# A change to a kernel

A Trainium2 kernel in Tile for eight cores. Each change is traced through the code before it is run; then its result is given, and at the end why.

## The inputs

From the reference program:

~~~python
D_MODEL = 1024
BATCH = 1
SEQ = 1024
DEPTH = 1
HEAD_DIM = 64
N_HEADS_A = 8
N_KV_A = 2
GQA_GROUP = N_HEADS_A // N_KV_A
N_HEADS_B = 8
WIDTH_A = N_HEADS_A * HEAD_DIM
WIDTH_B = N_HEADS_B * HEAD_DIM
KV_WIDTH_A = N_KV_A * HEAD_DIM
IN_WIDTH = WIDTH_A + 2 * KV_WIDTH_A + 3 * WIDTH_B
D_FF = 2816
CONV_WIDTH = 3
GRID_W = 64
ROPE_THETA = 10000.0
ROPE_AXIS_DIM = HEAD_DIM // 2
Q_BLOCK = 128
DIL_BLOCK = 64
DILATED_PATTERNS = ((128, 1), (512, 4), (2048, 16))
NORM_EPS = 1e-6
NEG_INF = -1e30
kernel_name = "hybrid_gqa_axialrope_dilated_alibi_convffn"
_drawn_inputs = setup_float32
def setup_float32(seed: int = 0) -> dict:
    key = jax.random.key(0)
    ks = jax.random.split(key, 16)
    f32 = jnp.float32
    def gain(k, n):
        return 1.0 + 0.05 * jax.random.normal(k, (n,), f32)
    return {
        "x": jax.random.normal(ks[0], (BATCH, SEQ, D_MODEL), f32),
        "norm1_g": gain(ks[1], D_MODEL),
        "w_in": jax.random.normal(ks[2], (D_MODEL, IN_WIDTH), f32) * D_MODEL ** -0.5,
        "qa_norm_g": gain(ks[3], HEAD_DIM),
        "ka_norm_g": gain(ks[4], HEAD_DIM),
        "qb_norm_g": gain(ks[5], HEAD_DIM),
        "kb_norm_g": gain(ks[6], HEAD_DIM),
        "outa_norm_g": gain(ks[7], WIDTH_A),
        "outb_norm_g": gain(ks[8], WIDTH_B),
        "w_out": jax.random.normal(ks[9], (WIDTH_A + WIDTH_B, D_MODEL), f32) * (WIDTH_A + WIDTH_B) ** -0.5,
        "norm2_g": gain(ks[10], D_MODEL),
        "w_up": jax.random.normal(ks[11], (D_MODEL, 2 * D_FF), f32) * D_MODEL ** -0.5,
        "conv_w": jax.random.normal(ks[12], (CONV_WIDTH, 2 * D_FF), f32) * CONV_WIDTH ** -0.5,
        "conv_b": 0.02 * jax.random.normal(ks[13], (2 * D_FF,), f32),
        "w_down": jax.random.normal(ks[14], (D_FF, D_MODEL), f32) * D_FF ** -0.5,
    }
def setup_float32(seed=0):
    import zlib
    import numpy as np
    out = dict(_drawn_inputs(seed))
    spreads = {}
    factors = {'conv_b': 4.717}
    for name, (base, spread) in spreads.items():
        noise = np.random.default_rng([zlib.crc32(name.encode()), seed]).standard_normal(out[name].shape)
        drawn = base * np.exp(spread * noise) if base else spread * noise
        out[name] = __import__('jax').numpy.asarray(drawn.astype(out[name].dtype))
    for name, factor in factors.items():
        out[name] = (out[name] * factor).astype(out[name].dtype)
    return out
def setup_inputs():
    return {k: jnp.asarray(v).astype(jnp.bfloat16) for k, v in setup_float32(0).items()}
~~~

## The kernel

This version passes the check below. Parts that the changes do not touch are left out, as marked.

~~~python
import contextlib
import numpy as np
import concourse.bass as bass
from concourse import mybir
BF = mybir.dt.bfloat16
F32 = mybir.dt.float32
I32 = mybir.dt.int32
A = mybir.AluOpType
AF = mybir.ActivationFunctionType
AX = mybir.AxisListType
ET = mybir.EngineType
EPS = 1e-6
NEG = -1e30
LIMIT = 0x41A00000
GRP = [list(range(8))]
def input_shard_spec():
    return {}
def _bf16(a):
    return np.ascontiguousarray(a.astype(mybir.dt.np(BF)))
def _tables():
    rows = 1024 // 64
    row = np.repeat(np.arange(rows, dtype=np.float32), 64)
    col = np.tile(np.arange(64, dtype=np.float32), rows)
# ... lines 24 to 26 left out
    C = np.concatenate([cr, cr, cc, cc], 1)
    S = np.concatenate([-sr, sr, -sc, sc], 1)
# ... lines 29 to 42 left out
def kernel(tc, ins, outs):
    nc = tc.nc
    V, S, G, T = nc.vector, nc.scalar, nc.gpsimd, nc.tensor
# ... lines 46 to 50 left out
    es = contextlib.ExitStack()
    def sbp(st, name, side="left", bufs=1):
        return st.enter_context(tc.sbuf_pool(name=name, bufs=bufs, side=side, reuse_waits="tile"))
    def psp(st, name, side="left", bufs=1):
        return st.enter_context(tc.psum_pool(name=name, bufs=bufs, side=side, reuse_waits="tile"))
    with es:
        cst = sbp(es, "cst")
        wts = sbp(es, "wts")
        ident = cst.tile([128, 128], BF, name="ident")
        vecT = cst.tile([128, 4, 44], F32, name="vecT")
        taps = cst.tile([128, 11, 4, 3, 33], BF, name="taps")
        gT = cst.tile([128, 3, 8], F32, name="gT")
        blk = cst.tile([128, 128], BF, name="blk")
        onesD = cst.tile([128, 128], BF, name="onesD")
        epsc = cst.tile([128, 1], F32, name="epsc")
        send = [cst.tile([128, 8, 66 + 2 * h], BF, name=f"send{h}") for h in range(2)]
        recv = [cst.tile([128, 8, 66 + 2 * h], BF, name=f"recv{h}") for h in range(2)]
        xown = [cst.tile([128, 8, 66 + 2 * h], BF, name=f"xown{h}") for h in range(2)]
        wout = wts.tile([128, 8, 1024], BF, name="wout")
        wup = [wts.tile([128, 8, 2, 256], BF, name=f"wup{i}") for i in range(11)]
        ea = contextlib.ExitStack()
        att = sbp(ea, "att", "right")
        pap = sbp(ea, "pap", "right", 3)
        eb = contextlib.ExitStack()
        p1 = sbp(eb, "p1")
        wk = sbp(eb, "wk", bufs=2)
        vec = att.tile([44, 4, 128], BF, name="vec")
        vg = att.tile([8, 3, 128], BF, name="vg")
        gq = p1.tile([128, 4, 64], BF, name="gq")
        gr = p1.tile([1, 4, 64], BF, name="gr")
        x_sb = p1.tile([128, 8, 1024], BF, name="x_sb")
        w_sb = p1.tile([128, 8, 6, 64], BF, name="w_sb")
        tab = p1.tile([128, 2, 8, 64], BF, name="tab")
        xT = p1.tile([128, 8, 1028], BF, name="xT")
        ropeC = p1.tile([128, 8, 2, 64], BF, name="ropeC")
        ropeS = p1.tile([128, 8, 2, 64], BF, name="ropeS")
        gsw = p1.tile([128, 2, 64], BF, name="gsw")
        ebt = att.tile([128, 640], BF, name="ebt")
        bias = att.tile([128, 640], BF, name="bias")
        def loadx(t0, n=1):
            nc.sync.dma_start(
                out=x_sb[:, t0 : t0 + n, :],
                in_=ins["x"][0, 128 * t0 : 128 * (t0 + n), :].rearrange("(t p) d -> p t d", p=128),
            )
        loadx(0)
        S.dma_start(out=ident[:], in_=d_id[:])
        S.dma_start(out=vg[0:8, 0, :], in_=ins["norm1_g"].rearrange("(j p) -> j p", p=128))
        for n, g in enumerate(["qa_norm_g", "qb_norm_g", "ka_norm_g", "kb_norm_g"]):
            S.dma_start(out=gr[:, n, :], in_=ins[g][:].rearrange("(o d) -> o d", o=1))
        S.preload_act_table_set("natural_log_exp_and_others")
        pid = nc.sync.partition_id()
        pidv = nc.vector.partition_id()
        wi = ins["w_in"]
        wqb = wi[:, 768:2304].rearrange("(k p) (i c) -> p k i c", p=128, i=3)
        wkv = wi[:, 512:768].rearrange("(k p) (i c) -> p k i c", p=128, i=2)
        wqa = wi[:, 0:512].rearrange("(k p) c -> p k c", p=128)
        for kk in range(2):
            ks = slice(4 * kk, 4 * kk + 4)
            nc.sync.dma_start(out=w_sb[:, ks, 0, :], in_=wqa[:, ks, bass.ds(pid * 64, 64)])
            for i in range(3):
                nc.sync.dma_start(out=w_sb[:, ks, 1 + 2 * i, :], in_=wqb[:, ks, i, bass.ds(pid * 64, 64)])
            for i in range(2):
                nc.sync.dma_start(out=w_sb[:, ks, 2 + 2 * i, :], in_=wkv[:, ks, i, bass.ds((pid // 4) * 64, 64)])
            if kk == 0:
                loadx(1)
        nc.sync.dma_start(out=tab[:], in_=d_cs[:])
        for t in range(2, 8):
            loadx(t)
        nc.sync.dma_start(out=ebt[:], in_=d_exp[bass.ds(pid, 1), :, :].rearrange("o p f -> (o p) f"))
        nc.sync.dma_start(out=bias[:], in_=d_bias[bass.ds(pid, 1), :, :].rearrange("o p f -> (o p) f"))
        wo = ins["w_out"].rearrange("(two r p) n -> two p r n", two=2, p=64)
        for r in range(8):
            for two in range(2):
                nc.sync.dma_start(out=wout[64 * two : 64 * two + 64, r, :], in_=wo[two, :, r, :])
        wu = ins["w_up"].rearrange("(k p) (g n) -> g p k n", p=128, g=2)
        for i in range(11):
            for g in range(2):
# ... lines 128 to 137 left out
        with ea:
            cc = ec.enter_context(tc.collective(replica_groups=GRP, shared_outs=[recv[0][:], recv[1][:]], sems=2))
            qTA = att.tile([128, 1024], BF, name="qTA")
            kTA = att.tile([128, 1024], BF, name="kTA")
            qTB = att.tile([128, 1024], BF, name="qTB")
            kTB = att.tile([128, 1024], BF, name="kTB")
            vv = att.tile([128, 8, 4, 64], BF, name="vv")
            vB4 = att.tile([128, 8, 128], BF, name="vB4")
            msx = p1.tile([128, 8], F32, name="msx")
            cab = att.tile([128, 2], F32, name="cab")
            cmx = att.tile([128, 1], F32, name="cmx")
            gab = p1.tile([128, 4, 64], F32, name="gab")
            gmx = p1.tile([128, 4], F32, name="gmx")
            gB = p1.tile([128, 64], BF, name="gB")
            gBT = att.tile([128, 1], F32, name="gBT")
# ... lines 153 to 155 left out
            for t in (qTA, qTB):
                V.memset(t[64:128, :], 0.0)
            G.dma_start(out=vg[0:8, 1, :], in_=ins["norm2_g"].rearrange("(j p) -> j p", p=128))
            G.dma_start(out=vg[0:8, 2, 0:64], in_=ins["outa_norm_g"].rearrange("(j p) -> j p", p=64))
            G.dma_start(out=vg[0:8, 2, 64:128], in_=ins["outb_norm_g"].rearrange("(j p) -> j p", p=64))
            G.dma_start(out=vec[0:44, 0:3, :], in_=ins["conv_w"].rearrange("w (j p) -> j w p", p=128))
            G.dma_start(out=vec[0:44, 3, :], in_=ins["conv_b"].rearrange("(j p) -> j p", p=128))
            for h in range(2):
                G.memset(send[h][:], 0.0)
            G.memset(vv[:, :, 1:3, :], 1.0)
            G.memset(vB4[:, :, 0:64], 1.0)
            G.memset(xT[:, :, 0:2], 0.0)
            G.memset(xT[:, :, 1026:1028], 0.0)
            man = lambda *e: tc.manual_schedule(engines=set(e))
            two = psp(es, "two", bufs=2)
            big = psp(ea, "big", "right", 2)
            po = psp(ea, "po", "right", 1)
            def bank():
                return two.tile([128, 512], F32, name="pt", tag="pt")
            def bankb():
                return two.tile([128, 8, 128], BF, name="ptb", tag="pt")
            def pair():
                return big.tile([128, 2, 512], F32, name="ps", tag="ps")
            def small(src, rows, n):
                ps = bankb()
                for s in range(n):
                    T.transpose(ps[:, s, 0:rows], src[0:rows, s, :], ident[0:rows, 0:rows])
                return ps[:, 0:n, 0:rows]
            def warm(n):
                ps = bank()
                for _ in range(n):
                    T.matmul(ps[:], ident[:], x_sb[:, 0, 0:512], start=True, stop=True)
            kr = kTB[:].rearrange("d (m r) -> d r m", r=4)
            qr = qTB[:].rearrange("d (m r) -> d r m", r=4)
            WIN = [
# ... lines 191 to 193 left out
            mx = att.tile([128, 24], F32, name="mx")
            mxb = att.tile([128, 24], BF, name="mxb")
            rc = att.tile([128, 2, 512], F32, name="rc")
            rcb = [rc[:, i, :].bitcast(BF).rearrange("p (a b) -> p a b", a=2) for i in range(2)]
            rb = rc[0:1].rearrange("p a b -> p (a b)")
            def span(h, t):
                lo, hi = max(128 * t - 64, 512 * h, 0), min(128 * t + 192, 512 * h + 512)
                return lo, hi, lo - 128 * t + 64
            class Attention:
                def __init__(self, h, slow, o=None):
                    self.h, self.slow, self.o, self.P = h, slow, o, {}
                    self.nB = 0
                    self.steps = [("a", 0), ("a", 1), ("a", 2), ("b1", 0), ("b2", 0), ("a", 3)]
                    if h:
                        self.steps = [("b1", 0), ("b2", 0), ("a", 0), ("a", 1), ("a", 2), ("a", 3)]
                def scores(self, n):
                    kind, i = self.steps[n]
                    h, slow, q0 = self.h, self.slow, 512 * self.h
                    ps = pair()
                    if slow:
                        P = rcb[n % 2]
                    else:
                        P = pap.tile([128, 2, 512], BF, name="P", tag="P")
                    self.P[n] = P
                    f = lambda ap: ap.rearrange("p a b -> p (a b)")
                    if kind == "a":
                        for u in range(2):
                            t = 2 * i + u
                            T.matmul(ps[:, u, :], kTA[:, 128 * t : 128 * t + 128], qTA[:, q0 : q0 + 512], start=True, stop=True)
                        S.activation(P[:], ps[:], AF.Exp)
                    elif kind == "b1":
                        for t, bk, off in WIN[h]:
                            lo, hi, e0 = span(h, t)
                            o = ps[:, bk, off : off + hi - lo]
                            T.matmul(o, kTB[:, 128 * t : 128 * t + 128], qTB[:, lo:hi], start=True, stop=not slow)
                            if slow:
                                T.matmul(o, ident[:], bias[:, e0 : e0 + hi - lo], start=False, stop=True)
                        S.activation(f(P[:])[:, 0:960], f(ps[:])[:, 0:960], AF.Exp)
                        if not slow:
                            V.tensor_tensor(
                                P[:, 0].rearrange("p (a b) -> p a b", a=2),
                                P[:, 0].rearrange("p (a b) -> p a b", a=2),
                                ebt[:, 0:256].unsqueeze(1).to_broadcast([128, 2, 256]),
                                A.mult,
                            )
                            for t, bk, off in WIN[h][2:]:
                                lo, hi, e0 = span(h, t)
                                o = P[:, bk, off : off + hi - lo]
                                V.tensor_tensor(o, o, ebt[:, e0 : e0 + hi - lo], A.mult)
                    else:
                        e0 = 256 + 128 * (1 - h)
                        for r in range(4):
                            for a in range(2):
                                o = ps[:, r // 2, 256 * (r % 2) + 128 * a : 256 * (r % 2) + 128 * a + 128]
                                T.matmul(
                                    o, kr[:, r, 128 * a : 128 * a + 128], qr[:, r, 128 * h : 128 * h + 128], start=True, stop=not slow
                                )
                                if slow:
                                    T.matmul(o, ident[:], bias[:, e0 + 128 * a : e0 + 128 * a + 128], start=False, stop=True)
                        S.activation(P[:], ps[:], AF.Exp)
                        if not slow:
                            g = lambda ap: ap.rearrange("p b (r c) -> p (b r) c", r=2)
                            V.tensor_tensor(g(P[:]), g(P[:]), ebt[:, e0 : e0 + 256].unsqueeze(1).to_broadcast([128, 4, 256]), A.mult)
                def to_b(self, out, lhsT, rhs):
                    self.nB += 1
                    T.matmul(out, lhsT, rhs, start=(self.nB == 1), stop=(self.nB == 13), skip_group_check=True)
                def values(self, n):
                    if self.o is None:
                        self.o = [po.tile([128, 512], F32, name=f"o{i}", tag=f"o{i}") for i in range(2)]
                    oA, oB = self.o
                    kind, i = self.steps[n]
                    h, q0, P = self.h, 512 * self.h, self.P.pop(n)
                    f = lambda ap: ap.rearrange("p a d -> p (a d)")
                    if kind == "a":
                        for u in range(2):
                            t = 2 * i + u
                            T.matmul(oA[:], f(vv[:, t, 0:2, :]), P[:, u, :], start=(t == 0), stop=(t == 7))
                    elif kind == "b1":
                        for t, bk, off in WIN[h]:
                            lo, hi, _e = span(h, t)
                            self.to_b(oB[:, lo - q0 : hi - q0], f(vv[:, t, 2:4, :]), P[:, bk, off : off + hi - lo])
                    else:
                        ov = oB[:].rearrange("p (m r) -> p r m", r=4)
                        for r in range(4):
                            for a in range(2):
                                c = 256 * (r % 2) + 128 * a
                                self.to_b(ov[:, r, :], vB4[:, 2 * r + a, :], P[:, r // 2, c : c + 128])
                def all(self):
                    for n in range(6):
                        self.scores(n)
                        if n > 1:
                            self.values(n - 2)
                    self.values(4)
                    self.values(5)
            psP, qns, psTs, chain = {}, {}, {}, {}
            def turn(t):
                psT = psTs[t] = bankb()
                for k in range(8):
                    T.transpose(psT[:, k, :], x_sb[:, t, 128 * k : 128 * k + 128], ident[:])
                V.tensor_copy(xT[:, :, 2 + 128 * t : 130 + 128 * t], psT[:])
            def sqx(t):
                scr = wk.tile([128, 1024], BF, name="scr")
                S.activation(scr[:], x_sb[:, t, :], AF.Square, accum_out=msx[:, t : t + 1])
            def project(t, k0=0, k1=8):
                if t % 2 == 0 and k0 == 0:
                    psP[t // 2] = pair()
                for k in range(k0, k1):
                    T.matmul(
                        psP[t // 2][:, t % 2, 0:384],
                        xT[:, k, 2 + 128 * t : 130 + 128 * t],
                        w_sb[:, k].rearrange("p i c -> p (i c)"),
                        start=(k == 0),
                        stop=(k == 7),
                    )
            def norms1(tp):
                t0 = 2 * tp
                ps = psP[tp]
                mm = wk.tile([128, 2, 5], F32, name="mm")
                e2 = wk.tile([128, 2], F32, name="e2")
                m4 = wk.tile([128, 2, 4], F32, name="m4")
                sq = wk.tile([128, 2, 256], BF, name="sq")
                r5 = wk.tile([128, 2, 5], F32, name="r5")
                S.activation(sq[:], ps[:, :, 0:256], AF.Square)
                V.tensor_scalar(mm[:, :, 4], msx[:, t0 : t0 + 2], 1.0 / 1024, EPS, A.mult, A.add)
                V.tensor_scalar(e2[:], msx[:, t0 : t0 + 2], EPS / 1024, EPS * EPS, A.mult, A.add)
                V.tensor_reduce(m4[:], sq[:].rearrange("p t (h d) -> p t h d", d=64), AX.X, A.add)
                V.scalar_tensor_tensor(
                    mm[:, :, 0:4], m4[:], 1.0 / 64, e2[:].unsqueeze(2).to_broadcast([128, 2, 4]), A.mult, A.add
                )
                chain[tp] = (mm, r5)
            def norms2(tp):
                t0 = 2 * tp
                ps = psP[tp]
                mm, r5 = chain[tp]
                S.activation(mm[:], mm[:], AF.Ln)
                S.activation(r5[:], mm[:], AF.Exp, scale=-0.5)
                qn = qns[tp] = wk.tile([128, 2, 2, 2, 64], BF, name="qn")
                V.tensor_tensor(
                    qn[:].rearrange("p u n a d -> p u (n a) d"),
                    ps[:, :, 0:256].rearrange("p u (h d) -> p u h d", d=64),
                    r5[:, :, 0:4].unsqueeze(3).to_broadcast([128, 2, 4, 64]),
                    A.mult,
                )
                t1 = wk.tile([128, 4, 64], BF, name="t1")
                qa = qn[:, :, :, 0, :].rearrange("p u n d -> p (u n) d")
                (V if tp == 3 else G).tensor_tensor(t1[:], qa, ropeC[:, t0 : t0 + 2].rearrange("p u n d -> p (u n) d"), A.mult)
                V.tensor_tensor(
                    vv[:, t0 : t0 + 2, 0:4:3, :],
                    ps[:, :, 256:384].rearrange("p u (h d) -> p u h d", d=64),
                    r5[:, :, 4:5].unsqueeze(3).to_broadcast([128, 2, 2, 64]),
                    A.mult,
                )
                chain[tp] = t1
            def norms3(tp):
                t0 = 2 * tp
                t1, qn = chain[tp], qns[tp]
                qa = qn[:, :, :, 0, :].rearrange("p u n d -> p (u n) d")
                t2 = wk.tile([128, 4, 64], BF, name="t2")
                hv = lambda ap: ap.rearrange("p u (b h i) -> p u b h i", b=2, h=2)
                for h in range(2):
                    V.tensor_tensor(
                        hv(t2[:])[:, :, :, h, :],
                        hv(qa)[:, :, :, 1 - h, :],
                        hv(ropeS[:, t0 : t0 + 2].rearrange("p u n d -> p (u n) d"))[:, :, :, h, :],
                        A.mult,
                    )
                V.tensor_tensor(qa, t1[:], t2[:], A.add)
            def rotate(tp):
                qn = qns[tp]
                psq = bankb().rearrange("p (n u) c -> p n u c", n=4)
                for u in range(2):
                    for n in range(2):
                        T.transpose(psq[:, n, u, :], qn[:, u, n].rearrange("p a d -> p (a d)"), ident[:])
                cs = slice(256 * tp, 256 * tp + 256)
                V.tensor_copy(qTA[0:64, cs], psq[0:64, 0].rearrange("p t c -> p (t c)"))
                V.tensor_copy(kTA[0:64, cs], psq[0:64, 1].rearrange("p t c -> p (t c)"))
                S.copy(qTB[0:64, cs], psq[64:128, 0].rearrange("p t c -> p (t c)"))
                S.mul(kTB[0:64, cs], psq[64:128, 1].rearrange("p t c -> p (t c)"), gBT[64:128, 0:1])
            def scale_w(E, k):
                w = w_sb[:, k].rearrange("p i c -> p (i c)")
                if E is S:
                    S.mul(w, w, gT[:, 0, k : k + 1])
                else:
                    E.tensor_scalar(w, w, gT[:, 0, k : k + 1], None, A.mult)
            with man(ET.PE, ET.Activation, ET.DVE):
                pg = bank()
                T.matmul(pg[:, 0:256], onesD[0:1, :], gr[:].rearrange("o n d -> o (n d)"), start=True, stop=True)
                V.tensor_copy(gT[:, 0:1, :], small(vg[:, 0:1, :], 8, 1))
                pgv = pg[:, 0:256].rearrange("p (n d) -> p n d", d=64)
                V.tensor_scalar(gq[:, 0:2, :], pgv[:, 0:2, :], 128.0, None, A.mult)
                V.tensor_scalar(gq[:, 2:4, :], pgv[:, 2:4, :], 1024.0, None, A.mult)
                sqx(0)
                turn(0)
                warm(6)
                V.tensor_tensor(gB[:], gq[:, 1, :], gq[:, 3, :], A.mult)
                V.scalar_tensor_tensor(gab[:], gq[:], -1.0, gq[:], A.mult, A.max)
                V.tensor_reduce(gmx[:], gab[:], AX.X, A.max)
                V.scalar_tensor_tensor(cab[:], gmx[:, 0:2], 64 * 1.02, gmx[:, 2:4], A.mult, A.mult)
                V.tensor_reduce(cmx[:], cab[:], AX.X, A.max)
                V.tensor_scalar(cab[:], cab[:], -1.0, None, A.mult)
                for k in range(4):
                    scale_w(V, k)
                turn(1)
                project(0, 0, 4)
                ps = bankb()
                T.transpose(ps[0:64, 0, :], gB[:], ident[:])
                V.tensor_copy(gBT[64:128, :], ps[0:64, 0, 0:1])
                gv = gq[:].rearrange("p (n two) d -> p n two d", two=2)[:, :, 0, :]
                sw = lambda ap: ap.rearrange("p n (b h i) -> p (n b) h i", b=2, h=2)
                for h in range(2):
                    V.tensor_copy(
                        sw(gsw[:])[:, :, h, :],
                        gq[:].rearrange("p (n two) (b h i) -> p n two b h i", two=2, b=2, h=2)[:, :, 0, :, 1 - h, :],
                    )
                sqx(1)
                warm(3)
                for k in range(4, 8):
                    scale_w(V if k % 2 else S, k)
                project(0, 4, 8)
                turn(2)
                project(1)
                turn(3)
                for n in range(2):
                    G.tensor_tensor(ropeC[:, :, n, :], tab[:, 0], gv[:, n : n + 1, :].to_broadcast([128, 8, 64]), A.mult)
                norms1(0)
                for n in range(2):
                    V.tensor_tensor(ropeS[:, :, n, :], tab[:, 1], gsw[:, n : n + 1, :].to_broadcast([128, 8, 64]), A.mult)
                sqx(2)
                norms2(0)
                sqx(3)
                for p in range(1, 4):
                    project(2 * p)
                    if p < 3:
                        turn(2 * p + 2)
                    else:
                        for kT, qT, i in ((kTA, qTA, 0), (kTB, qTB, 1)):
                            V.tensor_scalar(qT[64:65, :], kT[64:65, :], cab[64:65, i : i + 1], None, A.mult)
                        att0 = Attention(0, False)
                        att0.scores(0)
                    norms3(p - 1)
                    project(2 * p + 1)
                    if p < 3:
                        turn(2 * p + 3)
                    norms1(p)
                    rotate(p - 1)
                    if p < 3:
                        sqx(2 * p + 2)
                    norms2(p)
                    if p < 3:
                        sqx(2 * p + 3)
                att0.scores(1)
                norms3(3)
                att0.scores(2)
                att0.values(0)
                rotate(3)
                att0.scores(3)
                att0.values(1)
                for h in range(2):
                    V.tensor_copy(xown[h][:], xT[:, :, bass.ds(pidv * 64 + 512 * h, 66 + 2 * h)])
                creg = nc.values_load(
                    cmx[0:1, 0:1].bitcast(I32),
                    engines=[ET.PE, ET.Activation, ET.DVE],
                    skip_runtime_bounds_check_because="only compared with a constant",
                )
            eb.close()
            dr = ea.enter_context(tc.tile_pool(name="dr", bufs=1, space=bass.MemoryType.DRAM))
            dvb = dr.tile([1024, 64], BF, name="dvb")
            for a in range(2):
                G.dma_start(
                    out=dvb[512 * a : 512 * a + 512, :].rearrange("(t p) d -> p t d", p=128),
                    in_=vv[:, 4 * a : 4 * a + 4, 3, :],
                )
                G.dma_start(
                    out=vB4[:].rearrange("p (r a) d -> p a r d", a=2)[:, a, :, 64:128],
                    in_=dvb[512 * a : 512 * a + 512, :].rearrange("(p r) d -> p r d", r=4),
                )
            ffl = sbp(es, "ffl")
            wdn = ffl.tile([128, 22, 1024], BF, name="wdn")
            wd = ins["w_down"].rearrange("(j p) n -> p j n", p=128)
            for j in range(22):
                for c in range(2):
                    nc.sync.dma_start(out=wdn[:, j, 512 * c : 512 * c + 512], in_=wd[:, j, 512 * c : 512 * c + 512])
            NT = [64, 66]
            NW = [66, 68]
            x1 = [ffl.tile([128, 8, 66 + 2 * h], BF, name=f"x1{h}") for h in range(2)]
            hT = [ffl.tile([128, 8, 66 + 2 * h], BF, name=f"hT{h}") for h in range(2)]
            sq1 = ffl.tile([128, 8, 68], BF, name="sq1")
            xg = ffl.tile([128, 8, 68], BF, name="xg")
            mixn = ffl.tile([128, 8, 68], BF, name="mixn")
            rr = [ffl.tile([128, 68], BF, name=f"rr{i}") for i in range(2)]
            rf = ffl.tile([128, 68], F32, name="rf")
            def rstd(h, ps, out):
                W = NW[h]
                S.activation(rf[:, 0:W], ps[:, 0:W], AF.Ln, bias=epsc[:])
                S.activation(out[:, 0:W], rf[:, 0:W], AF.Exp, scale=-0.5)
            def gain(k):
                return lambda n: gT[:, k, :].unsqueeze(2).to_broadcast([128, 8, n])
            def tail1(h):
                W = NW[h]
                rv = recv[h][:, :, 0:W]
                E = G if h else V
                V.tensor_tensor(sq1[:, :, 0:W], rv, rv, A.mult)
                E.tensor_tensor(xg[:, :, 0:W], rv, gain(2)(W), A.mult)
                ps = bank()
                for k in range(8):
                    T.matmul(ps[:, 0:W], blk[:], sq1[:, k, 0:W], start=(k == 0), stop=(k == 7))
                rstd(h, ps, rr[0])
                V.tensor_tensor(mixn[:, :, 0:W], xg[:, :, 0:W], rr[0][:, 0:W].unsqueeze(1).to_broadcast([128, 8, W]), A.mult)
            def tail2(h, m0):
                W = NW[h]
                px = bank()
                pv = px[:, 0 : 4 * W].rearrange("p (m w) -> p m w", m=4)
                for i in range(4):
                    m = m0 + i
                    for k in range(8):
                        T.matmul(pv[:, i, :], wout[:, k, 128 * m : 128 * m + 128], mixn[:, k, 0:W], start=(k == 0), stop=(k == 7))
                V.tensor_tensor(x1[h][:, m0 : m0 + 4, 0:W], pv, xown[h][:, m0 : m0 + 4, 0:W], A.add)
                xv = x1[h][:, m0 : m0 + 4, 0:W]
                V.tensor_tensor(sq1[:, m0 : m0 + 4, 0:W], xv, xv, A.mult)
                (G if h else V).tensor_tensor(
                    xg[:, m0 : m0 + 4, 0:W], xv, gT[:, 1, m0 : m0 + 4].unsqueeze(2).to_broadcast([128, 4, W]), A.mult
                )
            def tail3(h):
                W = NW[h]
                ps = bank()
                for k in range(8):
                    T.matmul(ps[:, 0:W], onesD[:], sq1[:, k, 0:W], start=(k == 0), stop=(k == 7))
                rstd(h, ps, rr[1])
                V.tensor_tensor(hT[h][:, :, 0:W], xg[:, :, 0:W], rr[1][:, 0:W].unsqueeze(1).to_broadcast([128, 8, W]), A.mult)
            def maxima():
                for t in range(8):
# ... lines 525 to 534 left out
                    T.matmul(pb[:, 0, 0:n], qTB[0:64, 128 * t : 128 * t + 128], kTB[0:64, lo:hi], start=True, stop=False)
                    T.matmul(pb[:, 0, 0:n], ident[:], bias[:, e0 : e0 + n], start=False, stop=True)
                    r, a = t // 2, t % 2
                    T.matmul(pb[:, 1, 0:256], qr[0:64, r, 128 * a : 128 * a + 128], kr[0:64, r, :], start=True, stop=False)
                    for b in range(2):
                        i = 1 - (b - a)
                        T.matmul(
                            pb[:, 1, 128 * b : 128 * b + 128],
                            ident[:],
                            bias[:, 256 + 128 * i : 384 + 128 * i],
                            start=False,
                            stop=True,
                        )
                    V.reduce_max(mx[:, 8 + t : 9 + t], pb[:, 0, 0:n], AX.X)
# ... lines 549 to 551 left out
                for i in range(3):
                    pr = pair()
                    row = pr[0:1].rearrange("p a b -> p (a b)")
                    for t in range(8):
                        T.matmul(row[:, 128 * t : 128 * t + 128], mxb[:, 8 * i + t : 8 * i + t + 1], ident[:], start=True, stop=True)
                    if i == 0:
                        S.mul(qTA[64:65, :], row, -1.0)
                    elif i == 1:
                        S.copy(rb, row)
                    else:
                        rv = rb.rearrange("o (m r) -> o r m", r=4)
                        V.tensor_tensor(rv, rv, row.rearrange("o (r m) -> o r m", r=4), A.max)
                        S.mul(qTB[64:65, :], rb, -1.0)
            def divide(h, o, which):
                ol, oo = ((64, 0), (0, 64))[which]
                dst = rc[oo : oo + 64, which, :]
                S.activation(dst, o[which][ol : ol + 64, :], AF.Ln)
                S.activation(dst, dst, AF.Exp, scale=-1.0)
                V.tensor_tensor(
                    send[h][oo : oo + 64, :, 2:66],
                    o[which][oo : oo + 64, :].rearrange("p (t c) -> p t c", c=64),
                    dst.rearrange("p (t c) -> p t c", c=64),
                    A.mult,
                )
            def halo(h):
                s = send[h]
                V.tensor_copy(s[:, 1:8, 0:2], s[:, 0:7, 64:66])
                if h:
                    V.tensor_copy(s[:, 0, 0:2], send[0][:, 7, 64:66])
                    V.tensor_copy(s[:, 0:7, 66:68], s[:, 1:8, 2:4])
            def exchange(h):
                inc = cc.remote_dma_broadcast_einops(
                    recv[h][:], send[h][:], remote_sem=cc.sems[h], rearrange="R p S f -> S p R f"
                )
                cc.wait_inc(cc.sems[h], inc, acquire=[recv[h][:]])
            at = Attention(1, False)
            with man(ET.PE, ET.Activation, ET.DVE):
                att0.scores(4)
                att0.values(2)
                att0.scores(5)
                att0.values(3)
                at.scores(0)
                att0.values(4)
                att0.values(5)
                with tc.If(creg > LIMIT, preferred_fallthrough_block=False):
                    maxima()
                    Attention(0, True, att0.o).all()
                divide(0, att0.o, 1)
                divide(0, att0.o, 0)
                at.scores(1)
                halo(0)
                exchange(0)
                V.tensor_copy(gT[:, 1:3, :], small(vg[:, 1:3, :], 8, 2))
                V.tensor_copy(vecT[:], small(vec[:], 44, 4))
                at.scores(2)
                at.values(0)
                at.scores(3)
                at.values(1)
                at.scores(4)
                at.values(2)
                tail1(0)
                at.scores(5)
                at.values(3)
                tail2(0, 0)
                tail2(0, 4)
                at.values(4)
                tail3(0)
                at.values(5)
                with tc.If(creg > LIMIT, preferred_fallthrough_block=False):
                    Attention(1, True, at.o).all()
                divide(1, at.o, 1)
                divide(1, at.o, 0)
                halo(1)
                exchange(1)
            for w in range(3):
                for g in range(2):
                    for j in range(2):
                        G.tensor_copy(
                            taps[:, :, 2 * g + j, w, :],
                            vecT[:, w, 22 * g + j : 22 * g + 22 : 2].unsqueeze(2).to_broadcast([128, 11, 33]),
                        )
        ec.close()
        ffr = sbp(es, "ffr", "right")
        fw = sbp(es, "fw", "right", 2)
        fc = sbp(es, "fc", "right", 9)
        fg = sbp(es, "fg", "right", 4)
        act = [ffr.tile([128, 22, 64 + 2 * h], BF, name=f"act{h}") for h in range(2)]
        yT = ffr.tile([128, 8, 66], BF, name="yT")
        osb = [ffr.tile([66, 1024], BF, name=f"osb{h}") for h in range(2)]
        pu = psp(es, "pu", "right", 3)
        pd = psp(es, "pd", "right", 1)
        held = {}
        half = []
# ... lines 645 to 659 left out
        def up(h, i):
            W, n = NW[h], NT[h]
            ps = pu.tile([128, 512], F32, name="pu", tag="pu")
# ... lines 663 to 673 left out
            u = fw.tile([128, 4, W], BF, name="u", tag="u")
            S.copy(u[:], pv)
            m = fw.tile([128, 4, 3, n], BF, name="m", tag="m")
# ... lines 677 to 686 left out
            c = fc.tile([128, 4, n], BF, name="c", tag="c")
# ... lines 688 to 690 left out
        def glu(h, i):
            n = NT[h]
            c = held.pop((h, i))
            ge = fg.tile([128, 2, n], BF, name="ge", tag="ge")
            for j in range(2):
                b = 2 * i + j
                S.activation(ge[:, j], c[:, j], AF.Gelu_apprx_tanh, bias=vecT[:, 3, b : b + 1])
            G.tensor_tensor(act[h][:, 2 * i : 2 * i + 2, :], c[:, 2:4], ge[:], A.mult)
        d0 = pd.tile([128, 8, 64], F32, name="d0")
        d1 = pd.tile([128, 2, 512], F32, name="d1")
        dv = [[d0[:, m, :] for m in range(8)], [d1[:, m // 4, 66 * (m % 4) : 66 * (m % 4) + 66] for m in range(8)]]
        def down(h, j, m0=0, m1=8):
            for m in range(m0, m1):
                first = j == 0 and (m == 0 or (h == 1 and m == 4))
                T.matmul(
                    dv[h][m], wdn[:, j, 128 * m : 128 * m + 128], act[h][:, j, :], start=first, stop=(j == 21), skip_group_check=True
                )
        def rows(h, m0, m1):
            n = NT[h]
            src = d0[:, m0:m1, :] if h == 0 else d1[:, m0 // 4, 0:264].rearrange("p (m w) -> p m w", m=4)[:, m0 % 4 : (m1 - 1) % 4 + 1]
            V.tensor_tensor(yT[:, m0:m1, 0:n], src, x1[h][:, m0:m1, 1 : 1 + n], A.add)
        def cols(h, m0, m1):
            n = NT[h]
            ps = bankb()
            w = 128 * (m1 - m0)
            for m in range(m0, m1):
                T.transpose(ps[0:n, m - m0, :], yT[:, m, 0:n], ident[:])
            S.copy(osb[h][0:n, 128 * m0 : 128 * m1], ps[0:n].rearrange("p m c -> p (m c)")[:, 0:w])
        M = (ET.PE, ET.Activation, ET.DVE, ET.Pool)
        out = outs[0][0]
        pend = []
        def step(h, i, glus):
            up(h, i)
            for _ in range(glus):
                if pend:
                    glu(*pend.pop(0))
            pend.append((h, i))
# ... lines 728 to 743 left out
            def gather(dst, src, i):
                inc = c2.remote_dma_broadcast_einops(dst, src, remote_sem=c2.sems[i], repeat="R p f -> S p R f")
                c2.wait_inc(c2.sems[i], inc, acquire=[dst])
# ... lines 747 to 773 left out
~~~

## The check

Each version is built for the chip and then run in the instruction-level simulator with its race detector on. The run must end, and the outputs must be finite and agree with the reference within bounds. A version can fail by a data race, a semaphore race, a deadlock, NaN or inf, wrong values, a read of memory that it has not written, or a refusal by the build. The simulator fills memory that was never written with NaN and refuses most reads of bytes that still belong to an earlier tile. Tile gives a tile its slot at its first write; tiles of one tag take their slots in the order in which the code first writes them, while other ready work may be reordered; a deadlock over slots is found when the kernel is built.

## Change 1, to the kernel above

~~~diff
--- before.py
+++ after.py
@@ -70,7 +70,7 @@
         wup = [wts.tile([128, 8, 2, 256], BF, name=f"wup{i}") for i in range(11)]
         ea = contextlib.ExitStack()
         att = sbp(ea, "att", "right")
-        pap = sbp(ea, "pap", "right", 3)
+        pap = sbp(ea, "pap", "right", 4)
         eb = contextlib.ExitStack()
         p1 = sbp(eb, "p1")
         wk = sbp(eb, "wk", bufs=2)
@@ -93,10 +93,11 @@
                 in_=ins["x"][0, 128 * t0 : 128 * (t0 + n), :].rearrange("(t p) d -> p t d", p=128),
             )
         loadx(0)
+        loadx(1)
         S.dma_start(out=ident[:], in_=d_id[:])
         S.dma_start(out=vg[0:8, 0, :], in_=ins["norm1_g"].rearrange("(j p) -> j p", p=128))
         for n, g in enumerate(["qa_norm_g", "qb_norm_g", "ka_norm_g", "kb_norm_g"]):
-            S.dma_start(out=gr[:, n, :], in_=ins[g][:].rearrange("(o d) -> o d", o=1))
+            G.dma_start(out=gr[:, n, :], in_=ins[g][:].rearrange("(o d) -> o d", o=1))
         S.preload_act_table_set("natural_log_exp_and_others")
         pid = nc.sync.partition_id()
         pidv = nc.vector.partition_id()
@@ -111,8 +112,6 @@
                 nc.sync.dma_start(out=w_sb[:, ks, 1 + 2 * i, :], in_=wqb[:, ks, i, bass.ds(pid * 64, 64)])
             for i in range(2):
                 nc.sync.dma_start(out=w_sb[:, ks, 2 + 2 * i, :], in_=wkv[:, ks, i, bass.ds((pid // 4) * 64, 64)])
-            if kk == 0:
-                loadx(1)
         nc.sync.dma_start(out=tab[:], in_=d_cs[:])
         for t in range(2, 8):
             loadx(t)
@@ -290,7 +289,8 @@
                 psT = psTs[t] = bankb()
                 for k in range(8):
                     T.transpose(psT[:, k, :], x_sb[:, t, 128 * k : 128 * k + 128], ident[:])
-                V.tensor_copy(xT[:, :, 2 + 128 * t : 130 + 128 * t], psT[:])
+            def evac(t):
+                V.tensor_copy(xT[:, :, 2 + 128 * t : 130 + 128 * t], psTs.pop(t)[:])
             def sqx(t):
                 scr = wk.tile([128, 1024], BF, name="scr")
                 S.activation(scr[:], x_sb[:, t, :], AF.Square, accum_out=msx[:, t : t + 1])
@@ -322,32 +322,31 @@
                 )
                 chain[tp] = (mm, r5)
             def norms2(tp):
-                t0 = 2 * tp
-                ps = psP[tp]
                 mm, r5 = chain[tp]
                 S.activation(mm[:], mm[:], AF.Ln)
                 S.activation(r5[:], mm[:], AF.Exp, scale=-0.5)
+            def norms3(tp):
+                t0 = 2 * tp
                 qn = qns[tp] = wk.tile([128, 2, 2, 2, 64], BF, name="qn")
                 V.tensor_tensor(
                     qn[:].rearrange("p u n a d -> p u (n a) d"),
-                    ps[:, :, 0:256].rearrange("p u (h d) -> p u h d", d=64),
-                    r5[:, :, 0:4].unsqueeze(3).to_broadcast([128, 2, 4, 64]),
+                    psP[tp][:, :, 0:256].rearrange("p u (h d) -> p u h d", d=64),
+                    chain[tp][1][:, :, 0:4].unsqueeze(3).to_broadcast([128, 2, 4, 64]),
                     A.mult,
                 )
                 t1 = wk.tile([128, 4, 64], BF, name="t1")
                 qa = qn[:, :, :, 0, :].rearrange("p u n d -> p (u n) d")
                 (V if tp == 3 else G).tensor_tensor(t1[:], qa, ropeC[:, t0 : t0 + 2].rearrange("p u n d -> p (u n) d"), A.mult)
+                chain[tp] += (t1, qa)
+            def norms4(tp):
+                t0 = 2 * tp
+                mm, r5, t1, qa = chain[tp]
                 V.tensor_tensor(
                     vv[:, t0 : t0 + 2, 0:4:3, :],
-                    ps[:, :, 256:384].rearrange("p u (h d) -> p u h d", d=64),
+                    psP[tp][:, :, 256:384].rearrange("p u (h d) -> p u h d", d=64),
                     r5[:, :, 4:5].unsqueeze(3).to_broadcast([128, 2, 2, 64]),
                     A.mult,
                 )
-                chain[tp] = t1
-            def norms3(tp):
-                t0 = 2 * tp
-                t1, qn = chain[tp], qns[tp]
-                qa = qn[:, :, :, 0, :].rearrange("p u n d -> p (u n) d")
                 t2 = wk.tile([128, 4, 64], BF, name="t2")
                 hv = lambda ap: ap.rearrange("p u (b h i) -> p u b h i", b=2, h=2)
                 for h in range(2):
@@ -358,17 +357,29 @@
                         A.mult,
                     )
                 V.tensor_tensor(qa, t1[:], t2[:], A.add)
-            def rotate(tp):
+            def turnq(tp):
                 qn = qns[tp]
-                psq = bankb().rearrange("p (n u) c -> p n u c", n=4)
+                psq = psTs["q", tp] = bankb().rearrange("p (n u) c -> p n u c", n=4)
                 for u in range(2):
                     for n in range(2):
                         T.transpose(psq[:, n, u, :], qn[:, u, n].rearrange("p a d -> p (a d)"), ident[:])
+            def evacq(tp):
+                psq = psTs.pop(("q", tp))
                 cs = slice(256 * tp, 256 * tp + 256)
                 V.tensor_copy(qTA[0:64, cs], psq[0:64, 0].rearrange("p t c -> p (t c)"))
                 V.tensor_copy(kTA[0:64, cs], psq[0:64, 1].rearrange("p t c -> p (t c)"))
                 S.copy(qTB[0:64, cs], psq[64:128, 0].rearrange("p t c -> p (t c)"))
                 S.mul(kTB[0:64, cs], psq[64:128, 1].rearrange("p t c -> p (t c)"), gBT[64:128, 0:1])
+            def classes(a):
+                pv = psTs["v", a] = bank()[:, 0:256].rearrange("p (r d) -> p r d", r=4)
+                for i in range(4):
+                    for r in range(4):
+                        T.matmul(
+                            pv[32 * i : 32 * i + 32, r, :], ident[:, r:128:4], vv[:, 4 * a + i, 3, :], start=True, stop=True,
+                            tile_position=(0, 32 * i),
+                        )
+            def evacv(a):
+                V.tensor_copy(vB4[:].rearrange("p (r a) d -> p a r d", a=2)[:, a, :, 64:128], psTs.pop(("v", a)))
             def scale_w(E, k):
                 w = w_sb[:, k].rearrange("p i c -> p (i c)")
                 if E is S:
@@ -376,78 +387,92 @@
                 else:
                     E.tensor_scalar(w, w, gT[:, 0, k : k + 1], None, A.mult)
             with man(ET.PE, ET.Activation, ET.DVE):
+                V.tensor_copy(gT[:, 0:1, :], small(vg[:, 0:1, :], 8, 1))
+                sqx(0)
+                turn(0)
+                evac(0)
                 pg = bank()
                 T.matmul(pg[:, 0:256], onesD[0:1, :], gr[:].rearrange("o n d -> o (n d)"), start=True, stop=True)
-                V.tensor_copy(gT[:, 0:1, :], small(vg[:, 0:1, :], 8, 1))
                 pgv = pg[:, 0:256].rearrange("p (n d) -> p n d", d=64)
                 V.tensor_scalar(gq[:, 0:2, :], pgv[:, 0:2, :], 128.0, None, A.mult)
                 V.tensor_scalar(gq[:, 2:4, :], pgv[:, 2:4, :], 1024.0, None, A.mult)
-                sqx(0)
-                turn(0)
-                warm(6)
+                turn(1)
+                warm(5)
+                evac(1)
+                sqx(1)
                 V.tensor_tensor(gB[:], gq[:, 1, :], gq[:, 3, :], A.mult)
+                for k in range(4):
+                    scale_w(V, k)
+                project(0, 0, 4)
                 V.scalar_tensor_tensor(gab[:], gq[:], -1.0, gq[:], A.mult, A.max)
                 V.tensor_reduce(gmx[:], gab[:], AX.X, A.max)
                 V.scalar_tensor_tensor(cab[:], gmx[:, 0:2], 64 * 1.02, gmx[:, 2:4], A.mult, A.mult)
                 V.tensor_reduce(cmx[:], cab[:], AX.X, A.max)
                 V.tensor_scalar(cab[:], cab[:], -1.0, None, A.mult)
-                for k in range(4):
-                    scale_w(V, k)
-                turn(1)
-                project(0, 0, 4)
                 ps = bankb()
                 T.transpose(ps[0:64, 0, :], gB[:], ident[:])
                 V.tensor_copy(gBT[64:128, :], ps[0:64, 0, 0:1])
                 gv = gq[:].rearrange("p (n two) d -> p n two d", two=2)[:, :, 0, :]
                 sw = lambda ap: ap.rearrange("p n (b h i) -> p (n b) h i", b=2, h=2)
+                for k in range(4, 8):
+                    scale_w(V if k % 2 else S, k)
+                project(0, 4, 8)
                 for h in range(2):
                     V.tensor_copy(
                         sw(gsw[:])[:, :, h, :],
                         gq[:].rearrange("p (n two) (b h i) -> p n two b h i", two=2, b=2, h=2)[:, :, 0, :, 1 - h, :],
                     )
-                sqx(1)
-                warm(3)
-                for k in range(4, 8):
-                    scale_w(V if k % 2 else S, k)
-                project(0, 4, 8)
-                turn(2)
-                project(1)
-                turn(3)
                 for n in range(2):
                     G.tensor_tensor(ropeC[:, :, n, :], tab[:, 0], gv[:, n : n + 1, :].to_broadcast([128, 8, 64]), A.mult)
-                norms1(0)
+                turn(2)
+                evac(2)
+                project(1)
                 for n in range(2):
                     V.tensor_tensor(ropeS[:, :, n, :], tab[:, 1], gsw[:, n : n + 1, :].to_broadcast([128, 8, 64]), A.mult)
-                sqx(2)
-                norms2(0)
-                sqx(3)
+                att0 = Attention(0, False)
                 for p in range(1, 4):
+                    turn(2 * p + 1)
+                    evac(2 * p + 1)
+                    norms1(p - 1)
+                    sqx(2 * p)
                     project(2 * p)
+                    if p > 1:
+                        turnq(p - 2)
+                        evacq(p - 2)
                     if p < 3:
                         turn(2 * p + 2)
                     else:
+                        att0.scores(0)
+                    norms2(p - 1)
+                    norms3(p - 1)
+                    if p < 3:
+                        evac(2 * p + 2)
+                    norms4(p - 1)
+                    if p == 1:
                         for kT, qT, i in ((kTA, qTA, 0), (kTB, qTB, 1)):
                             V.tensor_scalar(qT[64:65, :], kT[64:65, :], cab[64:65, i : i + 1], None, A.mult)
-                        att0 = Attention(0, False)
-                        att0.scores(0)
-                    norms3(p - 1)
                     project(2 * p + 1)
-                    if p < 3:
-                        turn(2 * p + 3)
-                    norms1(p)
-                    rotate(p - 1)
-                    if p < 3:
-                        sqx(2 * p + 2)
-                    norms2(p)
-                    if p < 3:
-                        sqx(2 * p + 3)
+                    sqx(2 * p + 1)
+                norms1(3)
                 att0.scores(1)
+                turnq(2)
+                evacq(2)
+                norms2(3)
                 norms3(3)
+                classes(0)
+                norms4(3)
+                evacv(0)
                 att0.scores(2)
+                att0.scores(3)
                 att0.values(0)
-                rotate(3)
-                att0.scores(3)
+                turnq(3)
+                evacq(3)
+                classes(1)
+                evacv(1)
                 att0.values(1)
+                att0.scores(4)
+                att0.values(2)
+                att0.scores(5)
                 for h in range(2):
                     V.tensor_copy(xown[h][:], xT[:, :, bass.ds(pidv * 64 + 512 * h, 66 + 2 * h)])
                 creg = nc.values_load(
@@ -456,17 +481,6 @@
                     skip_runtime_bounds_check_because="only compared with a constant",
                 )
             eb.close()
-            dr = ea.enter_context(tc.tile_pool(name="dr", bufs=1, space=bass.MemoryType.DRAM))
-            dvb = dr.tile([1024, 64], BF, name="dvb")
-            for a in range(2):
-                G.dma_start(
-                    out=dvb[512 * a : 512 * a + 512, :].rearrange("(t p) d -> p t d", p=128),
-                    in_=vv[:, 4 * a : 4 * a + 4, 3, :],
-                )
-                G.dma_start(
-                    out=vB4[:].rearrange("p (r a) d -> p a r d", a=2)[:, a, :, 64:128],
-                    in_=dvb[512 * a : 512 * a + 512, :].rearrange("(p r) d -> p r d", r=4),
-                )
             ffl = sbp(es, "ffl")
             wdn = ffl.tile([128, 22, 1024], BF, name="wdn")
             wd = ins["w_down"].rearrange("(j p) n -> p j n", p=128)
@@ -586,11 +600,8 @@
                 cc.wait_inc(cc.sems[h], inc, acquire=[recv[h][:]])
             at = Attention(1, False)
             with man(ET.PE, ET.Activation, ET.DVE):
-                att0.scores(4)
-                att0.values(2)
-                att0.scores(5)
+                at.scores(0)
                 att0.values(3)
-                at.scores(0)
                 att0.values(4)
                 att0.values(5)
                 with tc.If(creg > LIMIT, preferred_fallthrough_block=False):
~~~

### Trace

1. The diff in order.
   - `pap` goes from 3 to 4 slots (1 KiB... `[128, 2, 512]` bf16 is 2 KiB per partition, so +2 KiB on the right side).
   - `loadx(1)` moves ahead on the sync queue; the four `gr` loads move to the Pool queue.
   - `turn` is split into `turn`/`evac`; `psTs` entries are popped by `evac`.
   - `norms2` keeps only the Ln and Exp; the PSUM readers of `psP` move to `norms3` (qn) and `norms4` (vv).
   - `rotate` becomes `turnq`/`evacq`, tag "pt".
   - `classes`/`evacv` are new: matmuls of `vv` by `ident` columns into a "pt" bank, then a copy to `vB4`. The DRAM bounce through `dvb` is removed.
   - The main sequence is reordered; att0's scores 4, 5 and values 2 move before `eb.close()`, and `at.scores(0)` precedes `att0.values(3)`.

2. Loads. Does anything read `gr` or `x_sb[:, 1]` earlier than its load? `pg` reads `gr` by a tile dependency that Tile turns into a wait, whichever queue carries the DMA. A plain copy on the Pool queue is legal. Closed by the same tile names being written and read.

3. `classes` operands. `ident[:, r:128:4]` is 128 rows by 32 columns, the moving operand `vv[:, 4 * a + i, 3, :]` is 128 by 64, the output is partitions 32i..32i+31, columns 64r..64r+63. `tile_position=(0, 32 * i)` agrees with input partition 0 and output partition 32i, as the Trainium skill's TensorE page asks of column tiles. The bank holds 256 fp32 columns, within 512. The repeated `start=True` clears bits over the bank and quadrant, but each region is written once and nothing accumulates, so no sum is lost. All tiles are column tiles with the same rows, so the row-tile collision does not apply.

4. `classes` values. Output partition 32i+m, class r takes token 128(4a+i)+4m+r = 512a+4(32i+m)+r. The removed path read `dvb[512a + 4p + r]` into `vB4` slot 2r+a. With p = 32i+m these are equal; for a=1, i=3, m=31, r=3 both give 1023. `vv[:, 4..7, 3]` is written by `norms4(2)` and `norms4(3)`, and `classes(1)` follows both. The content is right.

5. Tag "pt", 2 slots. First writes: small, turn(0), pg, turn(1), warm, gB transpose, turn(2), turn(3). `warm` takes pg's slot; pg's two `tensor_scalar` readers stand before it. The gB transpose takes turn(1)'s slot, and `evac(1)` stands before it. In trip p=2: turn(5), evac(5), turnq(0), evacq(0), turn(6), then evac(6) after norms3(1). Each new bank's predecessor-but-one is already evacuated earlier in code. Closed.

6. Tag "P", 4 slots. Scores 0, 1, 2, 3 fill all four before `values(0)`. `scores(4)` takes slot 0 after `values(0)`, `scores(5)` slot 1 after `values(1)`, `at.scores(0)` slot 2 after `values(2)`. All three values stand earlier on PE, so the fourth buffer is sufficient.

7. wk, 2 slots per tag. `qn` of pair 2 is written in norms3(2), after turnq(0) in trip 2; `qn` of pair 3 in norms3(3), after turnq(1) in trip 3. `mm`/`r5` of pair 2 follow norms4(0). No blocking.

8. Tag "ps", 2 slots A and B of two banks each. First writes in code order:
   - project(0): psP0 in A.
   - trip 1, project(2): psP1 in B.
   - trip 2, project(4): psP2 needs A, whose last reader is norms4(0) in trip 1. Free.
   - trip 3, project(6): psP3 needs B, whose last reader is norms4(1) in trip 2. Free.
   - trip 3, `att0.scores(0)`: needs A again, so every accessor of psP2 must be done.

   Who reads psP2? `norms1(2)` (`S.activation(sq[:], ps[:, :, 0:256], AF.Square)`), then `norms3(2)` (`psP[tp][:, :, 0:256]`) and `norms4(2)` (`psP[tp][:, :, 256:384]`). In trip 3 the printed order is norms1(2), sqx(6), project(6), turnq(1), evacq(1), `att0.scores(0)`, `norms2(2)`, `norms3(2)`, `norms4(2)`. So the tile asks for the slot ahead of its last two readers.

9. Is that only a stall, with DVE going on to release A? DVE has evacq(1) and then norms3(2), whose multiply reads `chain[tp][1]`, that is r5. r5 is written by `S.activation(r5[:], mm[:], AF.Exp, scale=-0.5)` in norms2(2), on ACT. What stands before it on ACT? `att0.scores(0)` ends with `S.activation(P[:], ps[:], AF.Exp)`, and comes earlier in code. The block is `man(ET.PE, ET.Activation, ET.DVE)`, a manual schedule naming all three engines, so their code order is kept, and the Trainium skill's PSUM page gives ACT's queue as strict FIFO.

   The chain: the scores(0) matmuls wait for A; A waits for norms3(2) and norms4(2) on DVE; DVE waits for r5; r5 on ACT stands behind the scores(0) Exp; that Exp waits for the scores(0) matmuls. This is a closed cycle.

10. Could slot B serve instead? B holds psP3, whose second half `project(7)` comes later on PE and whose readers norms3(3)/norms4(3) come later still. No slot is free. In the old order `norms2(2)` ran at the end of trip 2 and held both psP2 readers, so A was released before scores(0) in trip 3; the split moved them after it. In trips 1 and 2 the same position holds `turn(2p+2)` from tag "pt", so only p=3 is hit.

11. Remaining places. scores(0) reads `qTA`/`kTA` columns up to 511, filled by evacq(0) and evacq(1) before it; row 64 is set in trip 1 from `kT[64:65]` (the lines setting that row are left out). scores(4) reads all 1024 keys after evacq(3). values(4) reads `vB4` after both evacv. The added pool growth is 2 KiB; the total cannot be formed from the printed lines.

12. Weighing. Layout, indices, and the "pt", "P" and wk slots hold. The cycle in step 9 needs no particular timing: it follows from code order on three engines under manual scheduling, with two "ps" slots both held. It should be met when slots are allocated in the build, before any value is computed. The one doubt is whether the manual schedule would let ACT take norms2(2) ahead of the scores(0) Exp; the printed order speaks against it. The forecast is a deadlock.

Verdict before the run: it deadlocks (chance of passing: 4 in 100).

### Result

The version deadlocked.

~~~text
concourse.bass_interp.DeadlockException: Deadlock detected!
Tile ps_602 (needed by I-604, InstMatmult from kernel.py::221) is waiting for a slot of tag 'ps' (without tag= or offset=, a tile's tag is its name) of pool 'big' (bufs=2); all of that tag's slots are held by ps_513, ps_584.
If the tiles on a line above must be live at the same time, raise bufs= for their tag or give some of them another tag.
Core 0, ins I-605, InstMatmult from kernel.py::221 deadlocked waiting for instruction I-604, InstMatmult from kernel.py::221 to start in instruction I-605
Core 0, ins I-606, InstActivation from kernel.py::222 deadlocked waiting for instruction I-604, InstMatmult from kernel.py::221 to complete in instruction I-606
Core 0, ins I-606, InstActivation from kernel.py::222 deadlocked waiting for instruction I-605, InstMatmult from kernel.py::221 to complete in instruction I-606
Core 0, ins I-607, InstActivation from kernel.py::326 deadlocked waiting for instruction I-606, InstActivation from kernel.py::222 to start in instruction I-607
Core 0, ins I-608, InstActivation from kernel.py::327 deadlocked waiting for instruction I-607, InstActivation from kernel.py::326 to complete in instruction I-608
Core 0, ins I-610, InstTensorTensor from kernel.py::331 deadlocked waiting for instruction I-608, InstActivation from kernel.py::327 to complete in instruction I-610
Core 0, ins I-612, InstTensorTensor from kernel.py::339 deadlocked waiting for instruction I-610, InstTensorTensor from kernel.py::331 to complete in instruction I-612
Core 0, ins I-613, InstTensorTensor from kernel.py::344 deadlocked waiting for instruction I-608, InstActivation from kernel.py::327 to complete in instruction I-613
Core 0, ins I-613, InstTensorTensor from kernel.py::344 deadlocked waiting for instruction I-610, InstTensorTensor from kernel.py::331 to start in instruction I-613
Core 0, ins I-615, InstTensorTensor from kernel.py::353 deadlocked waiting for inst
~~~

## Trying a fix

Steps 8 to 10 found it: ps_602 is the scores(0) tile, ps_513 is psP2 and ps_584 is psP3. I-604/I-605 are its matmuls, I-606 its Exp, I-607/I-608 norms2(2), I-610 and I-613 the multiplies reading psP2. Placing scores(0) after norms4(2) breaks the cycle.

~~~diff
--- before.py
+++ after.py
@@ -442,6 +442,4 @@
                     if p < 3:
                         turn(2 * p + 2)
-                    else:
-                        att0.scores(0)
                     norms2(p - 1)
                     norms3(p - 1)
@@ -449,4 +447,6 @@
                         evac(2 * p + 2)
                     norms4(p - 1)
+                    if p == 3:
+                        att0.scores(0)
                     if p == 1:
                         for kT, qT, i in ((kTA, qTA, 0), (kTB, qTB, 1)):
~~~

ACT now reaches norms2(2) without the scores(0) Exp, so DVE finishes with psP2 and its slot frees. After the loop, scores(1) can reuse the scores(0) slot while psP3 waits for norms4(3). No slot is added. The printed tiles come to about 212,736 bytes per partition with the fourth P buffer, close under 208 KiB, and left-out lines may add some. That space and the column-tiled matmuls of classes are the remaining risks. Chance of passing: 85 in 100.

The patched version passed the check.

The run confirms that the cycle is gone, and that the column-tiled matmuls of `classes` and the fourth `P` buffer pass. It does not test those two alone, and the patched version was not run on a chip. The patch cures the fault itself. It gives up only the issue of the `scores(0)` Exp ahead of `norms2(2)` on ACT; PE's order is unchanged. The printed lines show no other place to mend.

## Why change 1 failed

A slot cannot be reused while its release stands behind work that waits for that slot. This comes from the check's statement on slots, the code order under `man(...)` and the message.

In the kernel before the change, `norms2(2)` did the Exp and the qn and vv reads at the end of trip 2, before `scores(0)`.

On a chip. The build stops while the instructions are being ordered, so no program exists and nothing reaches a chip.

The trace in hindsight. The forecast was right, and step 9 decided it: its chain is the one the message prints. Step 10 is loose in two places. "held both psP2 readers" miscounts: step 8 lists three, and `norms1(2)` is the other. "the split moved them after it" names only part of the edit: the calls `norms2(p - 1)` to `norms4(p - 1)` now all stand after `att0.scores(0)`, which puts the two reads after it in code and the Ln and Exp behind its Exp on ACT, and the latter closes the ACT side of the cycle. The doubt in step 12, that ACT might take `norms2(2)` first, is settled: the message has the Ln waiting for the `scores(0)` Exp to start. Step 11 overstates one read: `scores(0)` takes 512 columns of `qTA` but, with t = 0 and 1, only columns 0 to 255 of `kTA`; its conclusion is not affected. Step 11's space total rests on lines left out, but the patched version kept 4 slots in `pap` and passed, so it fits.

To carry over. When a software pipeline under a manual schedule is re-cut, list for each tag the accesses that must end before a slot is released, and check that neither they nor any work they depend on, on whatever engine, stands in its engine's order behind an instruction that waits, directly or through others, for that slot. An access that is only later in code, on an engine that nothing waiting for the slot holds up, does no harm.
